# A change to a kernel

A Trainium2 kernel in Tile. Each change is traced through the code before it is run; then its result is given, and at the end why.

## The inputs

From the reference program:

~~~python
D_MODEL = 1024
BATCH = 1
SEQ = 512
DEPTH = 2
CTX_LEN = 256
GRID_W = 64
N_DIR = 2
MIX_W = 512
N_BRANCH = 3
HG_HEADS = 4
HG_DK = 128
HG_DV = MIX_W // HG_HEADS
ML_HEADS = 4
ML_DV = MIX_W // ML_HEADS
ML_DQK = ML_DV // 2
LRU_W = MIX_W
LRU_BLOCKS = 8
LRU_BD = LRU_W // LRU_BLOCKS
LRU_C = 8.0
CONV_W = 4
CONV_LEFT = 2
FFN_HIDDEN = ((8 * D_MODEL // 3 + 255) // 256) * 256
CHUNK = 64
EPS = 1e-6
NEG_BIG = -1e30
LB_TINY = 1e-30
IN_SIZES = (
    HG_HEADS * HG_DK,
    HG_HEADS * HG_DV,
    HG_HEADS * HG_DV,
    N_DIR * HG_HEADS * HG_DK,
    ML_HEADS * ML_DQK,
    ML_HEADS * ML_DQK,
    ML_HEADS * ML_DV,
    ML_HEADS * ML_DV,
    N_DIR * ML_HEADS,
    N_DIR * ML_HEADS,
    LRU_W,
    LRU_W,
    N_BRANCH * D_MODEL,
)
N_IN = sum(IN_SIZES)
ML_FGATE_IDX = 9
N_MIX_PARTS = 12
kernel_name = 'hybrid_hgrn2_mlstm_rglru_dit_trunk'
~~~

The reference program's inputs, by name, type and shape:

~~~text
x: float32 [1, 512, 1024]
c: float32 [1, 1024]
ctx: float32 [1, 256, 1024]
c_ctx: float32 [1024]
w_ada: float32 [2, 1024, 6144]
b_ada: float32 [2, 6144]
ln1: float32 [2, 1024]
w_in: float32 [2, 1024, 8208]
b_in: float32 [2, 8208]
hg_lb_raw: float32 [2, 2, 512]
hg_norm: float32 [2, 512]
ml_norm: float32 [2, 512]
conv_w: float32 [2, 4, 512]
conv_b: float32 [2, 512]
lru_gate_w: float32 [2, 2, 2, 8, 64, 64]
lru_gate_b: float32 [2, 2, 2, 512]
lru_lambda: float32 [2, 2, 512]
w_branch: float32 [2, 3, 512, 1024]
w_out: float32 [2, 1024, 1024]
ln2: float32 [2, 1024]
w_ffn_in: float32 [2, 1024, 5632]
w_ffn_out: float32 [2, 2816, 1024]
final_norm: float32 [1024]
~~~

## The kernel

This version passes the check below. Parts that the changes do not touch are left out, as marked.

~~~python
from contextlib import ExitStack
from itertools import chain
import concourse.bass as bass
import concourse.tile as tile
from concourse import mybir
from concourse._compat import with_exitstack
F32 = mybir.dt.float32
F32R = mybir.dt.float32r
I32 = mybir.dt.int32
U8 = mybir.dt.uint8
AF = mybir.ActivationFunctionType
OP = mybir.AluOpType
AX = mybir.AxisListType
D = 1024
NK = 8
CTX = 256
LAT = 512
T = CTX + LAT
NCH = 6
GW = 64
GR = 8
FFN = 2816
HID_PARTS = ((0, 8), (8, 8), (16, 6))
EPS = 1e-6
LRU_C = 8.0
GELU_C = 0.7978845608028654
O_Q, O_V, O_G, O_F = 0, 512, 1024, 1536
O_MQ, O_MK, O_MV, O_MO = 2560, 2816, 3072, 3584
O_IG, O_LX, O_LY, O_GATE = 4096, 4112, 4624, 5136
ORD = ((0, 1, 2, 3, 4, 5), (1, 0, 5, 4, 3, 2))
LEVELS = (1, 2, 4, 8, 16, 32, 64)
BUFS = {
    "q": 2, "F": 4, "K": 4, "Q": 4, "ks": 3, "kt": 2, "sd": 2, "o": 2, "th": 2, "z": 1, "v": 6,
    "bh": 8, "hid": 17, "gt": 3, "ny": 4, "tok": 6, "aw": 12, "jk": 1, "zs": 4, "adar": 2, "xn": 8,
}
M_ORDER = (("kt", T), ("sd", T), ("ks", 384), ("F", T), ("v", T), ("z", T), ("o", T), ("th", T), ("q", T), ("K", T), ("Q", T))
HOIST = 4000
@with_exitstack
def trunk_kernel(ctx: ExitStack, tc: tile.TileContext, a: dict, out: bass.AP):
    nc = tc.nc
    PSUM = bass.MemoryType.PSUM
    const = ctx.enter_context(tc.tile_pool(name="const", bufs=1))
    hp = ctx.enter_context(tc.tile_pool(name="hp", bufs=16))
    wp = ctx.enter_context(tc.tile_pool(name="wp", bufs=2))
    sm = ctx.enter_context(tc.tile_pool(name="sm", bufs=4))
    pp = ctx.enter_context(tc.tile_pool(name="pp", bufs=4, space=PSUM))
    dr = ctx.enter_context(tc.tile_pool(name="dr", bufs=1, space=bass.MemoryType.DRAM))
# ... lines 48 to 50 left out
    def nm(p):
        n_names[0] += 1
        return f"{part[0]}{p}{n_names[0]}"
    pool = [None]
    def S(tag, n=T, dt=F32, p=128):
        return pool[0].tile([p, n], dt, tag=tag, name=nm(tag), bufs=BUFS[tag])
    def phase(name, order=()):
        st = ExitStack()
        pool[0] = st.enter_context(tc.tile_pool(name=name, bufs=1, reuse_waits="tile"))
        for tag, n in order:
            S(tag, n)
        return st
    def H():
        return hp.tile([128, T], F32R, tag="h", name=nm("h"))
    def small(n, tag, p=128, dt=F32, bufs=4):
        return sm.tile([p, n], dt, tag=tag, name=nm(tag), bufs=bufs)
    def acc(dt=F32):
        return pp.tile([128, 512], dt, tag="acc", name=nm("acc"))
    def mx(dt=F32):
        return pp.tile([128, 512], dt, tag="mx", name=nm("mx"), bufs=2)
    def pl(dt=F32):
        return pp.tile([128, 512], dt, tag="pl", name=nm("pl"), bufs=2)
    def dram(shape):
        n = nm("d")
        return dr.tile(shape, F32, tag=n, name=n)
    def raw(ap, off, dims):
        return bass.AP(tensor=ap.tensor, offset=ap.offset + off, ap=[ap.ap[0]] + [list(d) for d in dims])
    V, ACT, G, PE = nc.vector, nc.scalar, nc.gpsimd, nc.tensor
    def ld(o, i):
        nc.sync.dma_start(o, i)
    ii = const.tile([128, 128], I32, name="ii")
    jj = const.tile([128, 128], I32, name="jj")
    G.iota(ii, pattern=[[0, 128]], base=0, channel_multiplier=1)
    G.iota(jj, pattern=[[1, 128]], base=0, channel_multiplier=0)
    ident = const.tile([128, 128], F32, name="ident")
    V.tensor_tensor(ident, ii, jj, op=OP.is_equal)
    ones = const.tile([128, 1], F32, name="ones")
    V.memset(ones, 1.0)
    crow = const.tile([16, 128], F32, name="crow")
    ld(crow[0:8], a["c"].rearrange("b (k p) -> (b k) p", p=128))
    ld(crow[8:16], a["c_ctx"].rearrange("(k p) -> k p", p=128))
    stp = phase("stp")
    tokst, awt = [], {}
    def tok_load(j0, j1):
        for j in range(j0, j1):
            t = S("tok", D)
            ld(t, a["ctx"][0, j * 128:(j + 1) * 128] if j < 2 else a["x"][0, (j - 2) * 128:(j - 1) * 128])
            tokst.append(t)
    def ada_src(l, s, j):
        return a["w_ada"][l][s * 256:(s + 1) * 256, j * 512:(j + 1) * 512].rearrange("(k p) c -> p k c", p=128)
    def aw_load(j):
        awt[j] = []
        for s in range(4):
            w = S("aw", 1024).rearrange("p (k c) -> p k c", k=2)
            ld(w, ada_src(0, s, j))
            awt[j].append(w)
    def rows(ap):
        return ap.rearrange("(r p) -> r p", p=128)
# ... lines 109 to 111 left out
    for l in range(2):
        specs = [
            [("b_ada", rows(a["b_ada"][l]), 48), ("ln1", rows(a["ln1"][l]), 8)],
            [("ln2", rows(a["ln2"][l]), 8), ("conv_w", a["conv_w"][l].rearrange("j (t p) -> (j t) p", p=128), 16),
             ("conv_b", rows(a["conv_b"][l]), 4),
             ("gate_b", a["lru_gate_b"][l].rearrange("d z (t p) -> (d z t) p", p=128), 16),
             ("lam", a["lru_lambda"][l].rearrange("d (t p) -> (d t) p", p=128), 8),
             ("hgn", rows(a["hg_norm"][l]), 4), ("mln", rows(a["ml_norm"][l]), 4)],
            [("b_lo", rows(a["b_in"][l, 0:4096]), 32), ("b_hi", rows(a["b_in"][l, 4112:8208]), 32)],
        ]
        if l == 0:
            specs[2] += [("lb", a["hg_lb_raw"].rearrange("l d (t p) -> (l d t) p", p=128), 16),
                         ("fn", rows(a["final_norm"]), 8)]
        for i, sp_ in enumerate(specs):
            n = sum(s[2] for s in sp_)
            vt_ = const.tile([128, n], F32, name=f"vec{l}{i}")
            vtiles.append((sp_, vt_, n))
            r = 0
            for name, src, k in sp_:
                vec[l][name] = vt_[:, r:r + k]
                r += k
    def vec_dma(i):
        sp_, vt_, n = vtiles[i]
        st = small(128, "vst", bufs=2)
        r = 0
        for name, src, k in sp_:
            ld(st[r:r + k], src)
            r += k
        return st
    def vec_load(i, st=None):
        _, vt_, n = vtiles[i]
        st = st or vec_dma(i)
        ps = pl()
        PE.transpose(ps[:, :n], st[:n], ident[:n, :n])
        V.tensor_copy(vt_, ps[:, :n])
    ps = pl()
    PE.transpose(ps[:, :16], crow, ident[:16, :16])
    csb = const.tile([128, 16], F32, name="csb")
    V.tensor_copy(csb, ps[:, :16])
    csg = const.tile([128, 16], F32, name="csg")
    ACT.activation(csg, csb, AF.Sigmoid)
    V.tensor_tensor(csg, csg, csb, op=OP.mult)
    csk = const.tile([128, 8, 2], F32, name="csk")
    V.tensor_copy(csk, csg.rearrange("p (s k) -> p k s", s=2))
    vst0 = vec_dma(0)
    aw_load(0)
    tok_load(0, 2)
    aw_load(2)
    tok_load(2, 6)
    aw_load(1)
    mod = [const.tile([128, 48, 2], F32, name=f"mod{l}") for l in range(2)]
    def split_w(w, n, wh, wl):
        ACT.activation(wh[:, :n], w[:, :n], AF.Copy)
        V.tensor_tensor(wl[:, :n], w[:, :n], wh[:, :n].bitcast(F32), op=OP.subtract)
    WN = 1088
    def wtiles():
        w = wp.tile([128, WN], F32, tag="w", name=nm("w"), bufs=2)
        wh = wp.tile([128, WN], F32R, tag="wh", name=nm("wh"), bufs=3)
        wl = wp.tile([128, WN], F32R, tag="wl", name=nm("wl"), bufs=3)
        return w, wh, wl
    def wload(src, r0, nk, c0, ncol, extra=None):
        with tc.high_priority(hoist[0]):
            w, wh, wl = wtiles()
            cw = ncol + (extra[1] if extra else 0)
            n = nk * cw
            v = w[:, :n].rearrange("p (k c) -> p k c", k=nk)
            ld(v[:, :, :ncol], src[r0:r0 + nk * 128, c0:c0 + ncol].rearrange("(k p) c -> p k c", p=128))
            if extra:
                ld(v[:, :, ncol:], src[r0:r0 + nk * 128, extra[0]:extra[0] + extra[1]].rearrange("(k p) c -> p k c", p=128))
            split_w(w, n, wh, wl)
        return (wh[:, :n].rearrange("p (k c) -> p k c", k=nk), wl[:, :n].rearrange("p (k c) -> p k c", k=nk))
    def ada_bias(l, j, p2):
        b = vec[l]["b_ada"][:, 4 * j:4 * j + 4]
        V.tensor_tensor(mod[l][:, 4 * j:4 * j + 4, :], p2, b[:, :, None].to_broadcast([128, 4, 2]), op=OP.add)
    def ada_pe(j):
        ps = pl()
        for s in range(4):
            w = awt[j][s]
            for k in range(2):
                kk = 2 * s + k
                PE.matmul(ps[0:2, :], csk[:, kk, :], w[:, k, :], start=kk == 0, stop=kk == 7)
        if j == 0:
            vec_load(0, vst0)
        with tc.high_priority(HOIST):
            rw = S("adar", 512, p=2)
            V.tensor_copy(rw, ps[0:2, :])
            p2 = pl()
            for i in range(4):
                PE.transpose(p2[:, 2 * i:2 * i + 2], rw[:, i * 128:(i + 1) * 128], ident[0:2, 0:2])
            ada_bias(0, j, p2[:, 0:8].rearrange("p (i s) -> p i s", s=2))
    def ada_acc(ac, kk, wv):
        for i in range(2):
            if kk == 0:
                V.tensor_scalar(ac[i], wv, csk[:, kk, i:i + 1], None, op0=OP.mult)
            else:
                V.scalar_tensor_tensor(ac[i], wv, csk[:, kk, i:i + 1], ac[i], op0=OP.mult, op1=OP.add)
    def ada_reduce(l, j, ac):
        p2 = mx()
        for i in range(4):
            for k in range(2):
                PE.matmul(p2[:, 2 * i + k:2 * i + k + 1], ac[k][:, i * 128:(i + 1) * 128], ones, start=True, stop=True)
        ada_bias(l, j, p2[:, 0:8].rearrange("p (i s) -> p i s", s=2))
    def ada_steps(l, js):
        for j in js:
            ac = None
            for s in range(4):
                was, part[0] = part[0], f"ada{l}_{j}_"
                w = wp.tile([128, WN], F32, tag="w", name=nm("w"), bufs=2)
                wv = w[:, :1024].rearrange("p (k c) -> p k c", k=2)
                with tc.high_priority(HOIST):
                    ld(wv, ada_src(l, s, j))
                if s == 0:
                    ac = [S("ny", 512), S("ny", 512)]
                for k in range(2):
                    ada_acc(ac, 2 * s + k, wv[:, k, :])
                if s == 3:
                    ada_reduce(l, j, ac)
                part[0] = was
                yield
    nsc = [[const.tile([128, 8, 2], F32, name=f"nsc{l}{i}") for i in range(2)] for l in range(2)]
    def norm_scale(l, i, m0, m1):
        part = (1, 4)[i]
        lnv = vec[l][("ln1", "ln2")[i]]
        V.scalar_tensor_tensor(nsc[l][i][:, m0:m1], mod[l][:, part * 8 + m0:part * 8 + m1, :], 1.0,
                               lnv[:, m0:m1, None].to_broadcast([128, m1 - m0, 2]), op0=OP.add, op1=OP.mult)
    def rsqrt(o, x, shape, scale, eps, tag):
        n = 1
        for k in shape:
            n *= k
        def small(_, tg, dt=F32):
            t = sm.tile([128, n], dt, tag=tg, name=nm(tg))
            return t.rearrange("p (h c) -> p h c", h=shape[0]) if len(shape) > 1 else t
        h = small(n, tag + "h")
        V.tensor_scalar(h, x, scale, eps, op0=OP.mult, op1=OP.add)
        ti = small(n, tag + "i", dt=I32)
        V.tensor_scalar(ti, h.bitcast(I32), 1, None, op0=OP.logical_shift_right)
        V.tensor_scalar(ti, ti, -1, 0x5F3759DF, op0=OP.mult, op1=OP.add)
        y = ti.bitcast(F32)
        for it in range(3):
            t = small(n, tag + "t")
            V.tensor_tensor(t, y, y, op=OP.mult)
            V.scalar_tensor_tensor(t, t, -0.5, h, op0=OP.mult, op1=OP.mult)
            y2 = o if it == 2 else small(n, tag + "y")
            V.scalar_tensor_tensor(y2, t, 1.5, y, op0=OP.add, op1=OP.mult)
            y = y2
    def log1p_exp_neg_abs(o, x, n, tag):
        e = small(n, tag + "e", bufs=1)
        ACT.activation(e, x, AF.Abs)
        ACT.activation(e, e, AF.Exp, scale=-1.0)
        t = small(n, tag + "u", bufs=1)
        V.tensor_scalar(t, e, 2.0, None, op0=OP.add)
        V.reciprocal(t, t)
        V.tensor_tensor(e, e, t, op=OP.mult)
        y2 = small(n, tag + "v", bufs=1)
        V.tensor_tensor(y2, e, e, op=OP.mult)
# ... lines 267 to 270 left out
        V.scalar_tensor_tensor(p, p, 1.0, e, op0=OP.add, op1=OP.mult)
        V.tensor_scalar(o, p, 2.0, None, op0=OP.mult)
    class Stat:
        def __init__(self, n):
            self.n, self.sq = n, None
        def add(self, x):
            t = S("ny", 512)[:, :self.n]
            ACT.activation(t, x, AF.Square)
            if self.sq is None:
                self.sq = t
            else:
                V.tensor_tensor(self.sq, self.sq, t, op=OP.add)
        def bcast(self):
            nch = self.n // 128
            ps = mx()
            for c in range(nch):
                PE.matmul(ps[:, c:c + 1], self.sq[:, c * 128:(c + 1) * 128], ones, start=True, stop=True)
            rs = small(nch, "nrs")
            rsqrt(rs, ps[:, :nch], (nch,), 1.0 / D, EPS, "nr")
            pb = mx()
            for c in range(nch):
                PE.transpose(pb[:, c * 128:(c + 1) * 128], rs[:, c:c + 1].to_broadcast([128, 128]), ident)
            return pb
    def norm_mod(l, i, xs, st, segs, hv):
        n = st.n
        pb = st.bcast()
        shift = (0, 3)[i]
        for m in range(NK):
            y = S("ny", 512)[:, :n]
            V.tensor_tensor(y, xs[m], pb[:, :n], op=OP.mult)
            for o0, o1, s, view in segs:
                hi, lo = hv(m, o0, o1)
                sc = nsc[l][i][:, m, s:s + 1]
                sh = mod[l][:, shift * 8 + m, s:s + 1]
                yv = y[:, o0:o1]
                if view:
                    yv = view(yv)
                ACT.activation(hi, yv, AF.Identity, scale=sc, bias=sh)
                ACT.activation(yv, yv, AF.Identity, scale=sc, bias=sh)
                V.tensor_tensor(lo, yv, hi.bitcast(F32), op=OP.subtract)
    def dense(w, ah, al, groups, nk=NK, ao=0):
        wh, wl = w
        for off, n in groups:
            ps = acc()
            i = 0
            for k in range(nk):
                for A, B in ((wh, ah), (wh, al), (wl, ah)):
                    PE.matmul(ps[:, :n], A[:, k, :], B[k][:, off - ao:off - ao + n], start=(i == 0), stop=(i == 3 * nk - 1))
                    i += 1
            yield ps[:, :n], off, n
    ALL = ((0, 512), (512, 256))
    HG3 = ((0, 384), (384, 384))
    LATG = ((256, 512),)
    xsp = [dram([128, T]) for m in range(NK)]
    hh = [H() for _ in range(NK)]
    hl = [H() for _ in range(NK)]
    part[0] = "st_"
    trs = small(6, "trs", bufs=1)
    tss = small(6, "tss", bufs=1)
    for g0, g1 in ((0, 2), (2, 6)):
        for c in range(g0, g1):
            junk = S("jk", D)
            ACT.activation(junk, tokst[c], AF.Square, accum_out=tss[:, c:c + 1])
        rsqrt(trs[:, g0:g1], tss[:, g0:g1], (g1 - g0,), 1.0 / D, EPS, "tr")
        for c in range(g0, g1):
            V.tensor_scalar(tokst[c], tokst[c], trs[:, c:c + 1], None, op0=OP.mult)
    ada_pe(0)
    aw_load(3)
    v0w = [wload(a["w_in"][0], kh * 512, 4, O_V, 256) for kh in range(2)]
    ada_pe(2)
    for m0 in (0, 4):
        if m0:
            ada_pe(1)
            ada_pe(3)
        with tc.high_priority(HOIST if m0 else 0):
            norm_scale(0, 0, m0, m0 + 4)
        tp = {}
        for c0, c1, s_ in ((0, 2, 1), (2, 6, 0)):
            n = (c1 - c0) * 128
            for m in range(m0, m0 + 4):
                if s_ and m % 2 == 0:
                    pc = mx()
                tp[m, s_] = pc[:, (m % 2) * 256:(m % 2 + 1) * 256] if s_ else acc()
                for c in range(c0, c1):
                    PE.transpose(tp[m, s_][:, (c - c0) * 128:(c - c0 + 1) * 128], tokst[c][:, m * 128:(m + 1) * 128], ident)
            for m in range(m0, m0 + 4):
                sl = slice(c0 * 128, c1 * 128)
                sc, sh = nsc[0][0][:, m, s_:s_ + 1], mod[0][:, m, s_:s_ + 1]
                ps = tp[m, s_]
                z = S("zs", 512)[:, :n]
                ACT.activation(hh[m][:, sl], ps[:, :n], AF.Identity, scale=sc, bias=sh)
                if s_ or m % 2:
                    ACT.activation(z, ps[:, :n], AF.Identity, scale=sc, bias=sh)
                else:
                    V.tensor_scalar(z, ps[:, :n], sc, sh, op0=OP.mult, op1=OP.add)
                V.tensor_tensor(hl[m][:, sl], z, hh[m][:, sl].bitcast(F32), op=OP.subtract)
    stp.close()
    mlmask = const.tile([128, 2, 128], F32, name="mlmask")
    V.tensor_tensor(mlmask[:, 0], ii, jj, op=OP.is_le)
    V.tensor_tensor(mlmask[:, 1], ii, jj, op=OP.is_ge)
    V.tensor_scalar(mlmask, mlmask, 1.0, 1e30, op0=OP.subtract, op1=OP.mult)
    xr = const.tile([128, 128], I32, name="xr")
    V.tensor_tensor(xr, ii, jj, op=OP.bitwise_xor)
    lmask = {}
    for c in LEVELS:
        lt = small(128, "lt", bufs=2)
        V.tensor_scalar(lt, xr, float(2 * c), None, op0=OP.is_lt)
        lmask[c] = const.tile([128, 128], U8, name=f"lm{c}")
        V.scalar_tensor_tensor(lmask[c], xr, float(c), lt, op0=OP.is_ge, op1=OP.mult)
    rst = const.tile([64, T], F32, name="rst")
    G.memset(rst, 1.0)
    G.memset(rst[0:32].rearrange("p (c t) -> p c t", t=128)[:, :, 0:1], 0.0)
    G.memset(rst[32:64].rearrange("p (c t) -> p c t", t=128)[:, :, 127:128], 0.0)
    Pm = [[const.tile([128, 3, 128], F32, name=f"P{i}{g}") for g in range(2)] for i in range(2)]
    for i in range(2):
        for g in range(2):
            G.memset(Pm[i][g], 0.0)
    for i in range(1, len(vtiles)):
        vec_load(i)
    lb = const.tile([128, 2, 8], F32, name="lb")
    oml = const.tile([128, 2, 8], F32, name="oml")
    lbm = const.tile([128, 2, 8], F32, name="lbm")
    lr = vec[0]["lb"].rearrange("p (l d) -> p l d", l=2)
    lmx = small(8, "lbmx", bufs=1)
    V.tensor_tensor(lmx, lr[:, 0], lr[:, 1], op=OP.max)
    le = small(16, "lbe", bufs=1).rearrange("p (l d) -> p l d", l=2)
    V.tensor_tensor(le, lr, lmx[:, None, :].to_broadcast([128, 2, 8]), op=OP.subtract)
    ACT.activation(le, le, AF.Exp)
    lsum = small(8, "lbs", bufs=1)
    V.tensor_tensor(lsum, le[:, 0], le[:, 1], op=OP.add)
    V.reciprocal(lsum, lsum)
    V.tensor_tensor(le, le, lsum[:, None, :].to_broadcast([128, 2, 8]), op=OP.mult)
    V.tensor_tensor(lb[:, 0], le[:, 0], le[:, 0], op=OP.subtract)
    V.tensor_tensor(lb[:, 1], le[:, 0], le[:, 1], op=OP.add)
    V.tensor_tensor(lb[:, 1], lb[:, 1], le[:, 0], op=OP.subtract)
    V.tensor_scalar(oml, lb, -1.0, 1.0, op0=OP.mult, op1=OP.add)
    V.tensor_scalar(lbm, lb, 1e-30, None, op0=OP.max)
    sp8, nsp8 = [], []
    for l in range(2):
        nb = const.tile([128, 32], F32, name=f"negb{l}")
        V.tensor_scalar(nb, vec[l]["b_lo"], -1.0, None, op0=OP.mult)
        negb[l] = nb
        hb = const.tile([128, 64], F32, name=f"halfb{l}")
# ... lines 414 to 420 left out
        V.tensor_scalar(nl, nl, 0.0, None, op0=OP.max)
        s8 = const.tile([128, 8], F32, name=f"sp8{l}")
        V.tensor_tensor(s8, nl, l1, op=OP.add)
        V.tensor_scalar(s8, s8, LRU_C, None, op0=OP.mult)
        n8 = const.tile([128, 8], F32, name=f"nsp8{l}")
        V.tensor_scalar(n8, s8, -1.0, None, op0=OP.mult)
        sp8.append(s8)
        nsp8.append(n8)
    def bcol(l, c0):
        if c0 < 4096:
            return vec[l]["b_lo"][:, c0 // 128:c0 // 128 + 1]
        i = (c0 - 4112) // 128
        return vec[l]["b_hi"][:, i:i + 1]
    def nbcol(l, c0):
        return negb[l][:, c0 // 128:c0 // 128 + 1]
    def hbcol(l, c0):
        i = c0 // 128 if c0 < 4096 else 32 + (c0 - 4112) // 128
        return halfb[l][:, i:i + 1]
    qs = (nc.sync, nc.scalar)
    def layer(l, hh, hl):
        out_ch = range(NCH) if l == 0 else range(2, NCH)
        t0 = 0 if l == 0 else 256
        OG = ALL if l == 0 else LATG
        OT = slice(t0, T)
        no = T - t0
        c0_, nco = out_ch[0], len(out_ch)
        w_in = a["w_in"][l]
        def proj(c0, groups):
            w = wload(w_in, 0, NK, c0, 128)
            yield from dense(w, hh, hl, groups)
        def proj_tok(c0, ncol, extra, cb, ws=None):
            if ws is None:
                ws = [wload(w_in, kh * 512, 4, c0, ncol, extra) for kh in range(2)]
            n = ncol + (extra[1] if extra else 0)
            for c in range(NCH):
                ps = acc()
                i = 0
                for k in range(NK):
                    wh, wl = ws[k // 4]
                    for A, B in ((hh, wh), (hl, wh), (hh, wl)):
                        PE.matmul(ps[:, :n], A[k][:, c * 128:(c + 1) * 128], B[:, k % 4, :], start=(i == 0),
                                  stop=(i == 23))
                        i += 1
# ... lines 464 to 471 left out
        def v_half(hf):
            part[0] = f"L{l}v{hf}_"
            def cb(c, ps):
                V.tensor_tensor(vt[hf][c // 3][:, c % 3, :], ps[:, :256], vb[:, hf * 256:(hf + 1) * 256], op=OP.add)
            proj_tok(O_V + hf * 256, 256, None, cb, v0w if l == 0 and hf == 0 else None)
        def vhg(c, h):
            return vt[h // 2][c // 3][:, c % 3, (h % 2) * 128:(h % 2 + 1) * 128]
        za = [dram([128, T]) for _ in range(4)]
        zb = [dram([128, T]) for _ in range(4)]
        zc = [dram([128, T]) for _ in range(4)]
        def head_norm_out(os_, nw, gts, zs, tagp):
            k = len(os_)
            red = small(k * 6, tagp + "red", bufs=2).rearrange("p (h c) -> p h c", h=k)
# ... lines 485 to 492 left out
            for i, o in enumerate(os_):
# ... lines 494 to 496 left out
                for off, n in OG:
                    ps = mx()
                    for c in range(off // 128, (off + n) // 128):
                        PE.transpose(ps[:, c * 128 - off:(c + 1) * 128 - off], o[:, c * 128:(c + 1) * 128], ident)
                    V.scalar_tensor_tensor(z[:, off:off + n], ps[:, :n], nw(i), gts[i][:, off:off + n], op0=OP.mult, op1=OP.mult)
                ld(zs[i][:, OT], z[:, OT])
        def hgrn(h):
            part[0] = f"L{l}hg{h}_"
            P = Pm[h % 2]
            q = S("q")
            gt = S("th")
            def silu_proj(dst, col):
                for ps, off, n in proj(col, OG):
                    sl = dst[:, off:off + n]
                    ACT.activation(sl, ps, AF.Sigmoid, bias=bcol(l, col))
                    V.scalar_tensor_tensor(sl, ps, bcol(l, col), sl, op0=OP.add, op1=OP.mult)
            silu_proj(q, O_Q + h * 128)
            F = [S("F").rearrange("p (d t) -> p d t", d=2) for g in range(2)]
            K = [S("K").rearrange("p (d t) -> p d t", d=2) for g in range(2)]
            for d in range(2):
                col = O_F + d * 512 + h * 128
                om, lm = oml[:, l, d * 4 + h:d * 4 + h + 1], lbm[:, l, d * 4 + h:d * 4 + h + 1]
                for ps, off, n in proj(col, HG3):
                    g = off // 384
                    ACT.activation(F[g][:, 1 - d], ps, AF.Sigmoid, bias=bcol(l, col))
                    ACT.activation(K[g][:, d], ps, AF.Sigmoid, bias=nbcol(l, col), scale=-1.0)
                    V.tensor_scalar(F[g][:, 1 - d], F[g][:, 1 - d], om, lm, op0=OP.mult, op1=OP.add)
                    V.tensor_scalar(K[g][:, d], K[g][:, d], om, None, op0=OP.mult)
# ... lines 525 to 529 left out
            Q = []
            dps = pl()
            for g in range(2):
                a0, a1 = rng[g]
                s_, e_ = a0 * 128, a1 * 128
                ks = S("ks", 384)
                V.tensor_tensor(ks[:, s_:e_], K[g][:, 0, s_:e_], K[g][:, 1, s_:e_], op=OP.add)
                V.tensor_tensor(ks[:, s_:e_], ks[:, s_:e_], q[:, g * 384 + s_:g * 384 + e_], op=OP.mult)
                for c in range(a0, a1):
                    PE.matmul(dps[:, 3 * g + c:3 * g + c + 1], ks[:, c * 128:(c + 1) * 128], ones, start=True, stop=True)
                Qg = S("Q").rearrange("p (d t) -> p d t", d=2)
                V.tensor_tensor(Qg[:, :, s_:e_], F[g][:, :, s_:e_],
                                q[:, None, g * 384 + s_:g * 384 + e_].to_broadcast([128, 2, e_ - s_]), op=OP.mult)
                Q.append(Qg)
            dcol = small(6, "dcol", bufs=2)
            V.tensor_copy(dcol[:, c0_:], dps[:, c0_:NCH])
            nb = 384
            def comp(X, c, a0, a1):
                n = (a1 - a0) * 128
                dims = [[2 * c, n // (2 * c)], [384 + c, 2]] + ([[1, c]] if c > 1 else [])
                return raw(X[:, 0, 0:1], a0 * 128, dims)
            for c in LEVELS:
                for g in range(2):
# ... lines 553 to 556 left out
                    ACT.activation(raw(ks[:, 0:1], a0 * 128, dims), comp(K[g], c, a0, a1), AF.Copy)
                    pv = pl()
                    for j in range(a0, a1):
                        PE.matmul(pv[:, j * 128:(j + 1) * 128], ks[:, j * 128:(j + 1) * 128], comp(Q[g], c, j, j + 1),
                                  start=True, stop=True)
                    V.copy_predicated(P[g][:, a0:a1], lmask[c][:, None, :].to_broadcast([128, a1 - a0, 128]),
# ... lines 563 to 573 left out
            for d in range(2):
                kt = S("kt").rearrange("p (c k) -> p c k", c=NCH)
                need = sorted(ORD[d][:-1])
                for g in range(2):
                    cs = [c for c in need if c // 3 == g]
                    ps = mx()
                    for c in cs:
                        PE.transpose(ps[:, (c - 3 * g) * 128:(c - 3 * g + 1) * 128],
                                     K[g][:, d, (c - 3 * g) * 128:(c - 3 * g + 1) * 128], ident)
                    runs = []
                    for c in cs:
                        if runs and runs[-1][1] == c:
                            runs[-1][1] = c + 1
                        else:
# ... lines 588 to 592 left out
                for i0 in (0, 4):
                    ups = mx()
                    for i in range(i0, min(i0 + 4, 5)):
                        c = ORD[d][i]
                        us[i] = ups[:, (i - i0) * 128:(i - i0 + 1) * 128]
                        PE.matmul(us[i], kt[:, c], vhg(c, h), start=True, stop=True)
                for i in range(5):
                    c = ORD[d][i]
# ... lines 601 to 607 left out
            for g in range(2):
                a0, a1 = rng[g]
                ps = mx()
                for j in range(a0, a1):
                    c = 3 * g + j
                    po = ps[:, j * 128:(j + 1) * 128]
                    prev = [(d, ORD[d].index(c) - 1) for d in range(2) if ORD[d].index(c) > 0]
                    PE.matmul(po, P[g][:, j], vhg(c, h), start=True, stop=not prev)
                    for i, (d, ix) in enumerate(prev):
                        PE.matmul(po, Q[g][:, 1 - d, j * 128:(j + 1) * 128], st[d][:, ix], start=False, stop=i == len(prev) - 1)
                for j in range(a0, a1):
                    c = 3 * g + j
# ... lines 620 to 622 left out
        for hf in range(2):
            v_half(hf)
            hgrn(2 * hf)
            hoist[0] = HOIST
            hgrn(2 * hf + 1)
        gw = a["lru_gate_w"][l]
        def lru(i):
            part[0] = f"L{l}lru{i}_"
            x = S("q")
            for ps, off, n in proj(O_LX + i * 128, ALL):
                ACT.activation(x[:, off:off + n], ps, AF.Identity, bias=bcol(l, O_LX + i * 128))
            xc = S("F")
            cw = lambda j: vec[l]["conv_w"][:, j * 4 + i:j * 4 + i + 1]
# ... lines 636 to 646 left out
            for d in range(2):
                s_r, s_i = S("K"), S("K")
                for z, dst in ((0, s_r), (1, s_i)):
                    bi = (d * 2 + z) * 4 + i
                    for off, n in ALL:
                        ps = pl()
                        PE.matmul(ps[:, :n], wg[:, 2 * d + z], xc[:, off:off + n], start=True, stop=True)
                        ACT.activation(dst[:, off:off + n], ps[:, :n], AF.Sigmoid, bias=vec[l]["gate_b"][:, bi:bi + 1])
                av = S("Q")
                ACT.activation(av, s_r, AF.Exp, scale=nsp8[l][:, d * 4 + i:d * 4 + i + 1])
                ACT.activation(s_r, s_r, AF.Tanh, scale=sp8[l][:, d * 4 + i:d * 4 + i + 1])
                a2 = S("kt")
                V.tensor_tensor(a2, av, av, op=OP.mult)
# ... lines 660 to 672 left out
            for ps, off, n in proj(O_LY + i * 128, OG):
                ACT.activation(y[:, off:off + n], ps, AF.Identity, bias=bcol(l, O_LY + i * 128))
            ACT.activation(t2[:, OT], y[:, OT], AF.Square)
            V.tensor_scalar(t2[:, OT], t2[:, OT], 0.044715, 1.0, op0=OP.mult, op1=OP.add)
            V.tensor_tensor(t2[:, OT], t2[:, OT], y[:, OT], op=OP.mult)
            ACT.activation(th[:, OT], t2[:, OT], AF.Tanh, scale=GELU_C)
            V.scalar_tensor_tensor(y[:, OT], th[:, OT], 1.0, y[:, OT], op0=OP.add, op1=OP.mult)
            V.tensor_tensor(hs[0][:, OT], hs[0][:, OT], hs[1][:, OT], op=OP.add)
# ... lines 681 to 692 left out
            def cb(c, ps, hf=hf):
                V.tensor_tensor(mv[c][:, 2 * hf:2 * hf + 2, 0:128], ps[:, :256].rearrange("p (h v) -> p h v", h=2),
                                vbm[:, hf * 256:(hf + 1) * 256].rearrange("p (h v) -> p h v", h=2), op=OP.add)
                if hf == 1:
                    V.tensor_tensor(Gi[:, c].rearrange("p (d x) -> p d x", d=2)[:, :, 0:4],
                                    ps[:, 256:264].rearrange("p (d x) -> p d x", d=2),
                                    vbm[:, 512:520].rearrange("p (d x) -> p d x", d=2), op=OP.add)
                    V.tensor_tensor(fpre[:, c * 8:c * 8 + 8], ps[:, 264:272], vbm[:, 520:528], op=OP.add)
# ... lines 701 to 705 left out
        V.tensor_scalar(fpre, fpre, 0.0, None, op0=OP.min)
        V.tensor_tensor(Gf.rearrange("p c (d x) -> p (c d) x", d=2)[:, :, 0:4],
                        fpre.rearrange("p (c x) -> p c x", x=4), l1.rearrange("p (c x) -> p c x", x=4), op=OP.subtract)
        Ri, Rf = S("K", p=64), S("K", p=64)
        for Gx, R in ((Gi, Ri), (Gf, Rf)):
            for g in range(2):
                ps = mx()
                for c in range(3):
                    PE.transpose(ps[0:64, c * 128:(c + 1) * 128], Gx[:, 3 * g + c], ident)
                ACT.activation(R[:, g * 384:(g + 1) * 384], ps[0:64, :384], AF.Copy)
        m_, b_ = S("K", p=64), S("K", p=64)
# ... lines 717 to 727 left out
        V.tensor_copy(mp[32:64, 2:5], mch[32:64, 3:6, 0])
        V.tensor_tensor(Ri, Ri, b_, op=OP.subtract)
        V.tensor_tensor(b_, b_, m_, op=OP.subtract)
        uch = b_.rearrange("p (c t) -> p c t", t=128)
        ul = small(6, "ul", p=64, bufs=1)
# ... lines 733 to 744 left out
        ACT.activation(Rf, Rf, AF.Exp)
        ACT.activation(m_, m_, AF.Exp, scale=-1.0)
        colt = []
        for nm_, R in (("cC", Ri), ("cW", Rf), ("cE", m_)):
            ct = small(NCH * 64, nm_, bufs=1)
            ps = mx()
            for c in range(NCH):
                PE.transpose(ps[:, c * 64:(c + 1) * 64], R[:, c * 128:(c + 1) * 128], ident[:64, :64])
            V.tensor_copy(ct, ps[:, :384])
            colt.append(ct.rearrange("p (c r) -> p c r", c=NCH))
        cC, cW, cE = colt
        def mlstm(p):
# ... lines 757 to 760 left out
            for ps, off, n in proj(O_MK + p * 128, ALL):
                ACT.activation(kp[:, off:off + n], ps, AF.Identity, bias=bcol(l, O_MK + p * 128))
            ths = [S("th"), S("th")]
            for i in range(2):
                col = O_MO + (2 * p + i) * 128
                for ps, off, n in proj(col, OG):
                    ACT.activation(ths[i][:, off:off + n], ps, AF.Tanh, scale=0.5, bias=hbcol(l, col))
                V.tensor_scalar(ths[i][:, OT], ths[i][:, OT], 0.5, 0.5, op0=OP.mult, op1=OP.add)
            kt = S("kt")
            for g in range(2):
                ps = mx()
                for c in range(3):
                    PE.transpose(ps[:, c * 128:(c + 1) * 128], kp[:, (3 * g + c) * 128:(3 * g + c + 1) * 128], ident)
                ACT.activation(kt[:, g * 384:(g + 1) * 384], ps[:, :384], AF.Copy)
            wb, cst = [], []
# ... lines 776 to 781 left out
            for d in range(2):
# ... lines 783 to 791 left out
                for i0 in (0, 3):
                    ups = mx()
                    for i in range(i0, min(i0 + 3, 5)):
                        c = ORD[d][i]
                        us[i] = ups[:, (i - i0) * 129:(i - i0 + 1) * 129]
                        for b in range(2):
                            PE.matmul(us[i][64 * b:64 * b + 64], kw[:, c * 128 + 64 * b:c * 128 + 64 * b + 64], mv[c][:, 2 * p + b, :],
                                      start=True, stop=True)
                for i in range(5):
# ... lines 801 to 808 left out
            for c in out_ch:
# ... lines 810 to 820 left out
                for b in range(2):
                    ps = pl()
                    PE.matmul(ps[:, 0:128], kp[64 * b:64 * b + 64, c * 128:(c + 1) * 128],
                              qp[64 * b:64 * b + 64, c * 128:(c + 1) * 128], start=True, stop=True)
                    pu, uu = [t[:, :512].rearrange("p (d h t) -> p d h t", d=2, h=2)[:, :, b, :] for t in (pt, ub)]
                    V.tensor_tensor(pu, ps[:, None, 0:128].to_broadcast([128, 2, 128]), uu, op=OP.mult)
                for b in range(2):
                    po = mx()
                    for d in range(2):
                        ix = ORD[d].index(c) - 1
                        pv = po[:, d * 129:(d + 1) * 129]
                        k = 2 * d + b
                        PE.matmul(pv, pt[:, k * 128:(k + 1) * 128], mv[c][:, 2 * p + b, :], start=True, stop=ix < 0)
                        if ix >= 0:
                            PE.matmul(pv, wb[d][64 * b:64 * b + 64, c * 128:(c + 1) * 128],
                                      cst[d][64 * b:64 * b + 64, ix, :], start=False, stop=True)
                    rd = small(2, "mrd", bufs=4)
# ... lines 838 to 840 left out
                    o = hsl[b][:, c * 128:(c + 1) * 128]
                    ACT.activation(o, po[:, 0:128], AF.Identity, scale=rd[:, 0:1])
                    V.scalar_tensor_tensor(o, po[:, 129:257], rd[:, 1:2], o, op0=OP.mult, op1=OP.add)
            head_norm_out(hsl, lambda i: vec[l]["mln"][:, 2 * p + i:2 * p + i + 1], ths, zb[2 * p:2 * p + 2], "mn")
# ... lines 845 to 848 left out
        XO = t0
        def B(tag, dt=F32):
            return S(tag, no, dt)
        def gate(br, m, gt):
            col = O_GATE + br * D + m * 128
            for ps, off, n in proj(col, OG):
                ACT.activation(gt[:, off - XO:off - XO + n], ps, AF.Tanh, scale=0.5, bias=hbcol(l, col))
            return gt
        filler = iter(())
# ... lines 858 to 861 left out
        mh, mlo = [], []
        for n_, (br, zs) in enumerate(((0, za), (2, zc), (1, zb))):
            part[0] = f"L{l}br{br}_"
            bh, bl = [], []
            for i in range(4):
                z = B("gt")
                ld(z, zs[i][:, OT])
                zh, zl = B("bh", F32R), B("bh", F32R)
                ACT.activation(zh, z, AF.Copy)
                V.tensor_tensor(zl, z, zh.bitcast(F32), op=OP.subtract)
                bh.append(zh)
                bl.append(zl)
            gts = [gate(br, m, B("gt")) for m in range(2)] if n_ else []
            for m in range(NK):
                w = wload(a["w_branch"][l, br], 0, 4, m * 128, 128)
                gt = gts.pop(0) if n_ else mg[m]
                for ps, off, n in dense(w, bh, bl, OG, nk=4, ao=XO):
                    sl = slice(off - XO, off - XO + n)
                    V.scalar_tensor_tensor(gt[:, sl], gt[:, sl], 1.0, ps, op0=OP.add, op1=OP.mult)
                    if n_:
                        V.tensor_tensor(mg[m][:, sl], mg[m][:, sl], gt[:, sl], op=OP.add)
                if n_ == 2:
                    h_, l_ = B("hid", F32R), B("hid", F32R)
                    ACT.activation(h_, mg[m], AF.Copy, scale=0.5)
                    V.scalar_tensor_tensor(l_, mg[m], 0.5, h_.bitcast(F32), op0=OP.mult, op1=OP.subtract)
                    mh.append(h_)
                    mlo.append(l_)
                    mg[m] = None
                next(filler, None)
                if n_ and m + 2 < NK:
                    gts.append(gate(br, m + 2, B("gt")))
        for _ in filler:
            pass
        part[0] = f"L{l}out_"
        GA = (0, 512) if l == 0 else (256, 256)
        GB = (512, 256)
        xs = []
        for m in range(NK):
            x = B("bh")
            if l == 0:
# ... lines 902 to 904 left out
                for g in range(2):
                    ps = pl()
                    for c in range(3):
                        PE.transpose(ps[:, c * 128:(c + 1) * 128], tk[:, 3 * g + c], ident)
                    ACT.activation(x[:, g * 384:(g + 1) * 384], ps[:, :384], AF.Copy)
            else:
# ... lines 911 to 915 left out
        def segs(off, n):
            return [(o, e, 1 if o < CTX else 0) for o, e in ((off, min(off + n, CTX)), (max(off, CTX), off + n)) if o < e]
        def resid(m, part, ps, off, n):
            for o, e, s_ in segs(off, n):
                xv = xn[m][:, o - XO:e - XO]
                V.scalar_tensor_tensor(xv, ps[:, o - off:e - off], mod[l][:, part * 8 + m, s_:s_ + 1], xv, op0=OP.mult, op1=OP.add)
        if l == 0:
            norm_scale(0, 1, 0, 8)
        for off, n in (GA, GB):
            st = Stat(n)
            for m in range(NK):
                w = wload(a["w_out"][l], 0, NK, m * 128, 128)
                for ps, _, _ in dense(w, mh, mlo, ((off, n),), ao=XO):
                    if l == 0:
                        resid(m, 2, ps, off, n)
                    else:
                        c_ = (off - 256) // GR
                        xv = xs[m].rearrange("p (r c) -> p c r", c=GW)[:, c_:c_ + n // GR, :]
                        V.scalar_tensor_tensor(xn[m][:, off - 256:off - 256 + n].rearrange("p (c r) -> p c r", r=GR),
                                               ps.rearrange("p (c r) -> p c r", r=GR), mod[l][:, 16 + m, 0:1], xv, op0=OP.mult, op1=OP.add)
                st.add(xn[m][:, off - XO:off - XO + n])
            norm_mod(l, 1, [x[:, off - XO:off - XO + n] for x in xn], st, [(o - off, e - off, s_, None) for o, e, s_ in segs(off, n)],
                     lambda m, o, e: (h2h[m][:, off + o:off + e], h2l[m][:, off + o:off + e]))
        w_fi, w_fo = a["w_ffn_in"][l], a["w_ffn_out"][l]
# ... lines 940 to 942 left out
        def ffn_in(j, up, w, groups):
# ... lines 944 to 948 left out
            for ps, off, n in dense(w, h2h, h2l, groups):
                sl = slice(off - XO, off - XO + n)
                if not up:
                    ACT.activation(gt[:, sl], ps, AF.Sigmoid)
                    V.tensor_tensor(gt[:, sl], gt[:, sl], ps, op=OP.mult)
                else:
                    V.tensor_tensor(gt[:, sl], gt[:, sl], ps, op=OP.mult)
                    ACT.activation(zh[:, sl], gt[:, sl], AF.Copy)
                    V.tensor_tensor(zl[:, sl], gt[:, sl], zh[:, sl].bitcast(F32), op=OP.subtract)
        def wffn(j, up):
            return wload(w_fi, 0, NK, up * FFN + j * 128, 128)
        for pi, (j0, nj) in enumerate(HID_PARTS):
            part[0] = f"L{l}ffn{pi}_"
            units = [(j, up) for j in range(j0, j0 + nj) for up in range(2)]
            if pi == 0:
                ws = [wffn(*u) for u in units[:3]]
                for g in (GA, GB):
                    for u, w in zip(units[:3], ws):
                        if g is GB and not u[1]:
                            gt = hid[u[0]][0]
                            for ps, off, n in dense(w, h2h, h2l, (g,)):
                                sl = slice(off - XO, off - XO + n)
                                ACT.activation(gt[:, sl], ps, AF.Sigmoid)
                                V.tensor_tensor(gt[:, sl], gt[:, sl], ps, op=OP.mult)
                        else:
                            ffn_in(*u, w, (g,))
# ... lines 975 to 986 left out
        for _ in filler:
            pass
        if l == 0:
            norm_scale(1, 0, 0, 8)
            norm_scale(1, 1, 0, 8)
            nh, nl = [H() for _ in range(NK)], [H() for _ in range(NK)]
# ... lines 993 to 1013 left out
                def hv(m, o, e):
                    if off + o < CTX:
                        return nh[m][:, off + o:off + e], nl[m][:, off + o:off + e]
                    r0, r1 = (off + o - CTX) // GW, (off + e - CTX) // GW
                    return [t[m][:, CTX:T].rearrange("p (c r) -> p r c", r=GR)[:, r0:r1, :] for t in (nh, nl)]
# ... lines 1019 to 1043 left out
_INS = ['x', 'c', 'ctx', 'c_ctx', 'w_ada', 'b_ada', 'ln1', 'w_in', 'b_in', 'hg_lb_raw', 'hg_norm', 'ml_norm',
        'conv_w', 'conv_b', 'lru_gate_w', 'lru_gate_b', 'lru_lambda', 'w_branch', 'w_out', 'ln2',
        'w_ffn_in', 'w_ffn_out', 'final_norm']
_OUTS = [((1, 512, 1024), 'float32')]
def kernel(**inputs):
# ... lines 1049 to 1055 left out
    for name in _INS:
        v = _np.ascontiguousarray(inputs[name])
        arrays[f"in_{name}_dram"] = v
        args[name] = nc.dram_tensor(f"in_{name}_dram", v.shape, _mybir.dt.from_np(v.dtype), kind="ExternalInput").ap()
    outs = []
    for i, (shape, dtype) in enumerate(_OUTS):
        dt = _mybir.dt.from_np(_np.dtype(dtype))
        outs.append(nc.dram_tensor(f"out_{i}_dram", shape, dt, kind="ExternalOutput").ap())
# ... lines 1064 to 1068 left out
~~~

## The check

Each version is built for the chip and then run in the instruction-level simulator with its race detector on. The run must end, and the outputs must be finite and agree with the reference within bounds. A version can fail by a data race, a semaphore race, a deadlock, NaN or inf, wrong values, a read of memory that it has not written, or a refusal by the build. The simulator fills memory that was never written with NaN and refuses most reads of bytes that still belong to an earlier tile. Tile gives a tile its slot at its first write; tiles of one tag take their slots in the order in which the code first writes them, while other ready work may be reordered; a deadlock over slots is found when the kernel is built.

## Change 1, to the kernel above

~~~diff
--- before.py
+++ after.py
@@ -155,10 +155,10 @@
     V.tensor_copy(csk, csg.rearrange("p (s k) -> p k s", s=2))
     vst0 = vec_dma(0)
     aw_load(0)
+    aw_load(2)
     tok_load(0, 2)
-    aw_load(2)
+    aw_load(1)
     tok_load(2, 6)
-    aw_load(1)
     mod = [const.tile([128, 48, 2], F32, name=f"mod{l}") for l in range(2)]
     def split_w(w, n, wh, wl):
         ACT.activation(wh[:, :n], w[:, :n], AF.Copy)
@@ -190,8 +190,6 @@
             for k in range(2):
                 kk = 2 * s + k
                 PE.matmul(ps[0:2, :], csk[:, kk, :], w[:, k, :], start=kk == 0, stop=kk == 7)
-        if j == 0:
-            vec_load(0, vst0)
         with tc.high_priority(HOIST):
             rw = S("adar", 512, p=2)
             V.tensor_copy(rw, ps[0:2, :])
@@ -206,7 +204,7 @@
             else:
                 V.scalar_tensor_tensor(ac[i], wv, csk[:, kk, i:i + 1], ac[i], op0=OP.mult, op1=OP.add)
     def ada_reduce(l, j, ac):
-        p2 = mx()
+        p2 = pl()
         for i in range(4):
             for k in range(2):
                 PE.matmul(p2[:, 2 * i + k:2 * i + k + 1], ac[k][:, i * 128:(i + 1) * 128], ones, start=True, stop=True)
@@ -327,43 +325,57 @@
     part[0] = "st_"
     trs = small(6, "trs", bufs=1)
     tss = small(6, "tss", bufs=1)
-    for g0, g1 in ((0, 2), (2, 6)):
+    GRP = ((0, 2, 1), (2, 6, 0))
+    tp = {}
+    def st_norm(g):
+        g0, g1, _ = GRP[g]
         for c in range(g0, g1):
             junk = S("jk", D)
             ACT.activation(junk, tokst[c], AF.Square, accum_out=tss[:, c:c + 1])
         rsqrt(trs[:, g0:g1], tss[:, g0:g1], (g1 - g0,), 1.0 / D, EPS, "tr")
         for c in range(g0, g1):
             V.tensor_scalar(tokst[c], tokst[c], trs[:, c:c + 1], None, op0=OP.mult)
+    def st_transpose(g, m0):
+        c0, c1, _ = GRP[g]
+        for m in range(m0, m0 + 4):
+            if g == 0 and m % 2 == 0:
+                pc = mx()
+            tp[m, g] = acc() if g else pc[:, (m % 2) * 256:(m % 2 + 1) * 256]
+            for c in range(c0, c1):
+                PE.transpose(tp[m, g][:, (c - c0) * 128:(c - c0 + 1) * 128], tokst[c][:, m * 128:(m + 1) * 128], ident)
+    def st_mod(g, m0):
+        c0, c1, s_ = GRP[g]
+        n = (c1 - c0) * 128
+        for m in range(m0, m0 + 4):
+            sl = slice(c0 * 128, c1 * 128)
+            sc, sh = nsc[0][0][:, m, s_:s_ + 1], mod[0][:, m, s_:s_ + 1]
+            ps = tp[m, g]
+            z = S("zs", 512)[:, :n]
+            ACT.activation(hh[m][:, sl], ps[:, :n], AF.Identity, scale=sc, bias=sh)
+            if m % 2:
+                ACT.activation(z, ps[:, :n], AF.Identity, scale=sc, bias=sh)
+            else:
+                V.tensor_scalar(z, ps[:, :n], sc, sh, op0=OP.mult, op1=OP.add)
+            V.tensor_tensor(hl[m][:, sl], z, hh[m][:, sl].bitcast(F32), op=OP.subtract)
     ada_pe(0)
     aw_load(3)
+    vec_load(0, vst0)
+    st_norm(0)
+    ada_pe(2)
+    norm_scale(0, 0, 0, 4)
+    st_transpose(0, 0)
+    st_mod(0, 0)
+    ada_pe(1)
+    st_norm(1)
+    st_transpose(1, 0)
+    st_mod(1, 0)
+    ada_pe(3)
+    norm_scale(0, 0, 4, 8)
     v0w = [wload(a["w_in"][0], kh * 512, 4, O_V, 256) for kh in range(2)]
-    ada_pe(2)
-    for m0 in (0, 4):
-        if m0:
-            ada_pe(1)
-            ada_pe(3)
-        with tc.high_priority(HOIST if m0 else 0):
-            norm_scale(0, 0, m0, m0 + 4)
-        tp = {}
-        for c0, c1, s_ in ((0, 2, 1), (2, 6, 0)):
-            n = (c1 - c0) * 128
-            for m in range(m0, m0 + 4):
-                if s_ and m % 2 == 0:
-                    pc = mx()
-                tp[m, s_] = pc[:, (m % 2) * 256:(m % 2 + 1) * 256] if s_ else acc()
-                for c in range(c0, c1):
-                    PE.transpose(tp[m, s_][:, (c - c0) * 128:(c - c0 + 1) * 128], tokst[c][:, m * 128:(m + 1) * 128], ident)
-            for m in range(m0, m0 + 4):
-                sl = slice(c0 * 128, c1 * 128)
-                sc, sh = nsc[0][0][:, m, s_:s_ + 1], mod[0][:, m, s_:s_ + 1]
-                ps = tp[m, s_]
-                z = S("zs", 512)[:, :n]
-                ACT.activation(hh[m][:, sl], ps[:, :n], AF.Identity, scale=sc, bias=sh)
-                if s_ or m % 2:
-                    ACT.activation(z, ps[:, :n], AF.Identity, scale=sc, bias=sh)
-                else:
-                    V.tensor_scalar(z, ps[:, :n], sc, sh, op0=OP.mult, op1=OP.add)
-                V.tensor_tensor(hl[m][:, sl], z, hh[m][:, sl].bitcast(F32), op=OP.subtract)
+    for g in range(2):
+        st_transpose(g, 4)
+        with tc.high_priority(HOIST if g == 0 else 0):
+            st_mod(g, 4)
     stp.close()
     mlmask = const.tile([128, 2, 128], F32, name="mlmask")
     V.tensor_tensor(mlmask[:, 0], ii, jj, op=OP.is_le)
~~~

### Trace

1. The diff, hunk by hunk.
 - Loads: the order becomes aw_load(0), aw_load(2), tok_load(0,2), aw_load(1), tok_load(2,6). Tags "aw" (12 slots) and "tok" (6), sync queue.
 - `ada_pe`: the lines `if j == 0: vec_load(0, vst0)` are removed. They touched a "pl" bank and the const tile `vec00`.
 - `ada_reduce`: `p2 = mx()` becomes `p2 = pl()`; both tags have 2 banks.
 - Start section: the token norm, transposes and modulation become `st_norm`, `st_transpose`, `st_mod`. They touch `trs`, `tss`, tags "jk", "zs", "acc", "mx", and the `tp` dictionary.
 - Call order: `ada_pe(0)`, `aw_load(3)`, `vec_load(0, vst0)`, `st_norm(0)`, `ada_pe(2)`, `norm_scale(0, 0, 0, 4)` and onward; `v0w` moves later.

2. Load order. Do slots for "aw" run out? The first three loads write 4 tiles each, 12 in all, which is `"aw": 12`. `aw_load(3)` writes tiles 13 to 16, which take the slots of j=0. Their last readers are the eight matmuls of `ada_pe(0)`, which precede that call and need only `csk` and those four tiles. The loads of `aw_load(3)` wait for those matmuls, which wait on nothing later. "tok" takes 6 tiles in 6 slots. No cycle arises here.

3. `ada_reduce` on "pl". The tile is filled by eight one-column matmuls, each `start=True, stop=True`, then read by `ada_bias`, and not held afterwards. The Trainium skill's PSUM page says that a first matmul clears written-bits over the bank and not data, so finished columns keep their values. Groups here are closed one by one, so no partial sum is lost. The 4 acc, 2 mx and 2 pl banks still add to 8.

4. The removed `vec_load(0, vst0)`. Who writes `vec[0]["b_ada"]`, and before which read? In the specs loop, `vec[l][name] = vt_[:, r:r + k]` makes `b_ada` of l=0 the columns 0:48 of `vec00`, a [128, 56] const tile. The only printed writer of a vec tile is `V.tensor_copy(vt_, ps[:, :n])` in `vec_load`.
 `vec_load` is called with index 0 in one place after the change, below `aw_load(3)`. The later loop is `for i in range(1, len(vtiles))`, so it skips 0. `vec_dma(0)` writes only the staging tile `vst`.

5. First trip, `ada_pe(0)`, in code order after the change. The matmuls fill `ps[0:2, :]`; `V.tensor_copy(rw, ps[0:2, :])`; four transposes write `p2[:, 0:8]`. Then `ada_bias(0, 0, ...)` takes `b = vec[l]["b_ada"][:, 0:4]` and runs `V.tensor_tensor(mod[0][:, 0:4, :], p2, b...)`.
 At that point no instruction has been traced that writes `vec00`. Could the scheduler put the later write first? Dependencies come from the order of accesses in the code. The read comes first, so the later `V.tensor_copy(vt_, ...)` is a write after that read and is ordered behind it, not ahead of it.
 The omitted lines 109 to 111 stand before the specs loop that creates `vec00`, so they cannot fill it. No omitted block lies between the `vec_load` definition and this call that could hold such a write: lines 267 to 270 are inside a helper function's body. The bias read therefore meets 128 partitions by 4 columns that nothing has written.

6. What would follow from those values? `mod[0][:, 0:4, :]` is the shift for m = 0 to 3, read by `st_mod(0, 0)` as `sh`. Memory never written holds NaN in this simulator, so a value run would carry NaN into `hh[0]` to `hh[3]`. The read itself comes before that.

7. Trips j = 2, 1, 3. These calls stand below `vec_load(0, vst0)`, so their bias columns 8:12, 4:8 and 12:16 are written before use. `norm_scale(0, 0, 0, 4)` reads `mod` columns 8 to 11 (j=2) and `ln1`, both ready. `norm_scale(0, 0, 4, 8)` reads columns 12 to 15 after `ada_pe(3)`. Only j=0 is affected.

8. The start helpers. In `st_transpose(0, 0)`, `pc` is made at m=0 and m=2, so `tp[0,0]` to `tp[3,0]` are 256-column halves of two "mx" banks. `st_transpose(1, 0)` writes four "acc" banks, read by `st_mod(1, 0)` before `st_transpose(1, 4)` reuses them. `tokst[0:2]` are scaled by `st_norm(0)` and `tokst[2:6]` by `st_norm(1)`, each before its transposes, and `trs` columns 0:2 and 2:6 are disjoint. `st_mod` with group 0 and even m now uses `V.tensor_scalar` from PSUM, which VectorE may read. The `g == 0` high priority changes readiness order only. Nothing fails here.

9. Forecast. The slots, PSUM tags and split helpers close. The moved `vec_load` leaves `ada_pe(0)` reading `b_ada` columns 0 to 3 with no earlier writer on any schedule. NaN would be its consequence, and a build stop over an unplaced tile is a lesser possibility. The first failure expected is a read of memory never written.

Verdict before the run: it reads memory that it has not written, or goes out of bounds (chance of passing: 3 in 100).

### Result

The version read memory that it had not written, or went out of bounds.

~~~text
RuntimeError: Attempt to read data for sbuf tensor vec00_86 (id: 11) accessed memory that's uninitialized
~~~

## Trying a fix

Step 5 found it: vec00_86 is the const tile vec00, and ada_pe(0) reads its b_ada columns before vec_load(0, vst0) writes them. A repair must trace that load before the first ada_bias; placing it above ada_pe(0) keeps the helper free of it.

~~~diff
--- before.py
+++ after.py
@@ -358,7 +358,7 @@
                 V.tensor_scalar(z, ps[:, :n], sc, sh, op0=OP.mult, op1=OP.add)
             V.tensor_tensor(hl[m][:, sl], z, hh[m][:, sl].bitcast(F32), op=OP.subtract)
+    vec_load(0, vst0)
     ada_pe(0)
     aw_load(3)
-    vec_load(0, vst0)
     st_norm(0)
     ada_pe(2)
~~~

The copy into vec00 now precedes every ada_bias and norm_scale, so each bias read depends on a write. vst0 was loaded before the aw tiles, so its transpose waits on nothing later. Its pl bank is released by the copy; ada_pe(0) then holds two pl tiles at most, matching the two banks. What remains is a fault hidden further on, in the reordered start or in ada_reduce on pl; steps 2, 3 and 8 make that unlikely. Chance of passing: 88 in 100.

The patched version passed the check.

The pass confirms that `vec_load(0, vst0)` above `ada_pe(0)` closes the fault and that no hidden one showed in this check; the patched version was not run on a chip. It is a cure: the bias read now has a producer. It gives up only the late position of that one call. Returning it to `ada_pe` under `if j == 0:` would be another place. No run tested the other hunks alone.

## Why change 1 failed

The deciding rule is that a tile's write has to be traced before its first read, since dependencies follow the order of accesses in the code. The message and the check's description show that the read met unwritten memory; the order of dependencies is the argument of step 5, and the patched run agrees with it. Before the change, `if j == 0: vec_load(0, vst0)` stood ahead of `ada_bias` and protected the read. On a chip, by the code, leftover bytes would be added as bias and used by `st_mod` as shift; that is not run.

The trace in hindsight. Step 4 found the sole printed writer, and step 5 decided the case by the order of read and write. The recounts hold: 48 + 8 = 56 columns, 12 "aw" tiles before `aw_load(3)`, 4 + 2 + 2 = 8 PSUM banks, and columns 8:12, 4:8 and 12:16 for j = 2, 1, 3. The message settles step 9's doubt between a refused read and a build stop. The patched version keeps the other changes, which supports steps 2, 3, 7 and 8 in the simulator only. The verdict did not rest on left-out lines: step 5 argued from their places that they cannot fill the tile. The NaN of step 6 was not observed.

To carry over. When the write of a tile is moved later in the code, check every read that now stands ahead of it, including reads inside the first call of a helper, following name aliases such as `vec[l]["b_ada"]` back to the tile and its writers.
